# A change to a kernel

A Trainium2 kernel in Tile. Each change is traced through the code before it is run; then its result is given, and at the end why.

## The inputs

From the reference program:

~~~python
D_MODEL = 1024
BATCH = 1
SEQ = 2048
DEPTH = 1
DEC_BATCH = 1
DEC_SEQ = 64
PAST_LEN = 1024
CHUNK = 64
N_META = 16
EPS = 1e-6
F32 = jnp.float32
SSD_HEADS = 8
SSD_HEAD_DIM = 64
SSD_INNER = SSD_HEADS * SSD_HEAD_DIM
SSD_GROUPS = 2
SSD_STATE = 128
SSD_CONV = 4
SSD_CONV_DIM = SSD_INNER + 2 * SSD_GROUPS * SSD_STATE
SSD_IN = SSD_INNER + SSD_CONV_DIM + SSD_HEADS
RW_HEADS = 8
RW_HEAD_DIM = 64
RW_DIM = RW_HEADS * RW_HEAD_DIM
RW_DECAY_LORA = 64
RW_A_LORA = 64
RW_GATE_LORA = 128
RW_IN = 3 * RW_DIM + RW_DECAY_LORA + RW_A_LORA + RW_GATE_LORA
RW_GN_EPS = 64e-5
HG_HEADS = 4
HG_KEY = 128
HG_VAL = 128
HG_KDIM = HG_HEADS * HG_KEY
HG_VDIM = HG_HEADS * HG_VAL
HG_IN = 2 * HG_KDIM + 2 * HG_VDIM
D_MIX = SSD_INNER + RW_DIM + HG_VDIM
N_IN = SSD_IN + RW_IN + HG_IN
D_FF = -(-8 * D_MODEL // (3 * 256)) * 256
EXP_CLAMP = 60.0
kernel_name = 'hymba_ssd_rwkv7_hgrn2_stream_step'
~~~

The reference program's inputs, by name, type and shape:

~~~text
x_prompt: float32 [1, 2048, 1024]
x_sample: float32 [1, 64, 1024]
state_ssm: float32 [1, 1, 8, 64, 128]
state_conv: float32 [1, 1, 3, 1024]
state_rwkv: float32 [1, 1, 8, 64, 64]
state_shift: float32 [1, 1, 1792]
state_hgrn: float32 [1, 1, 4, 128, 128]
meta_tokens: float32 [16, 1024]
norm1_w: float32 [1, 1024]
w_in: float32 [1, 1024, 5384]
conv_w: float32 [1, 4, 1024]
conv_b: float32 [1, 1024]
dt_bias: float32 [1, 8]
a_log: float32 [1, 8]
d_skip: float32 [1, 8]
ssd_norm_w: float32 [1, 512]
rw_mu: float32 [1, 1792]
rw_w0: float32 [1, 512]
rw_w2: float32 [1, 64, 512]
rw_a0: float32 [1, 512]
rw_a2: float32 [1, 64, 512]
rw_g2: float32 [1, 128, 512]
rw_kk: float32 [1, 512]
rw_ka: float32 [1, 512]
rw_rk: float32 [1, 512]
rw_lnx_w: float32 [1, 512]
rw_lnx_b: float32 [1, 512]
hg_lb_logits: float32 [1, 512]
hg_norm_w: float32 [1, 512]
w_out: float32 [1, 1536, 1024]
norm2_w: float32 [1, 1024]
w_gate: float32 [1, 1024, 2816]
w_up: float32 [1, 1024, 2816]
w_down: float32 [1, 2816, 1024]
final_norm_w: float32 [1024]
~~~

## The kernel

This version passes the check below. Parts that the changes do not touch are left out, as marked.

~~~python
import math
from contextlib import ExitStack
import numpy as np
import concourse.bass as bass
import concourse.tile as tile
from concourse import mybir
F32 = mybir.dt.float32
F32R = mybir.dt.float32r
BF16 = mybir.dt.bfloat16
U8 = mybir.dt.uint8
AF = mybir.ActivationFunctionType
ALU = mybir.AluOpType
PSUM = bass.MemoryType.PSUM
DRAM = bass.MemoryType.DRAM
MUL, ADD, SUB, MAX, MIN = ALU.mult, ALU.add, ALU.subtract, ALU.max, ALU.min
P = 128
D = 1024
KD = D // P
DFF = 2816
NFF = DFF // P
NT = 17
LEN = [80] + [128] * 16
CHUNKS = [[0, 1, 2], [3, 4, 5], [6, 7, 8], [9, 10, 11], [12, 13, 14], [15, 16]]
BLOCKS = [[0, 1], [2, 3], [4, 5]]
EARLY = [[0, 1, 2], [3, 4, 5], [6, 7, 8]]
LATE = [[9, 10, 11, 12], [13, 14, 15, 16]]
GB, SB_ = 2, 3
RB, WB = 3, 5
HEAD = 4
EPS = 1e-6
CDEC = math.exp(-0.5)
CF = 2
GKS = 1
GLO = 3
URB = 6
RWX, HSX, HSD = 1.08, 1.03, 6.0
COL = 1 / 2360
AHEAD = 4
KOUT = [8, 9, 10, 11, 0, 1, 2, 3, 4, 5, 6, 7]
DB, UB = 1, 5
DSTEP = (-1, 2, 6, 9)
FW = 3
NH = 4
SWITCH = 18
PRE = 3
TAIL = 4
CW = 384
Z0, XBC0, DT0, RW0, HG0 = 0, 512, 1536, 1544, 3336
_CV = {}
_n = 0
for _name, _w in (
    ("convw", 32), ("convb", 8), ("ssdw", 4), ("mu", 14),
    ("kk", 4), ("ka", 4), ("rk", 4), ("lnw", 4), ("lnb", 4), ("lbl", 4), ("hgw", 4),
    ("shift0", 14), ("conv0", 24), ("wa0", 8), ("vmask", 1), ("smask", 1),
):
    _CV[_name] = (_n, _n + _w)
    _n += _w
NCV = _n
NCB = 24
def _bc(ap, dim, n):
    u = ap.unsqueeze(dim)
    shape = list(u.shape)
    shape[dim] = n
    return u.broadcast_to(shape)
def body(tc, A, O):
    nc = tc.nc
    V, S, G, T = nc.vector, nc.scalar, nc.gpsimd, nc.tensor
    sbs = BLOCKS
    last_tile = CHUNKS[sbs[-1][-1]][-1]
    es = ExitStack()
    def pool(st, name, bufs=1, **kw):
        return st.enter_context(tc.tile_pool(name=name, bufs=bufs, **kw))
    cst = pool(es, "cst")
    stA = ExitStack()
    mc = pool(stA, "mc", side="right")
    dram = pool(es, "scr", space=DRAM)
    uid = [0]
    def mk(p, shape, dt=F32, tag=None, bufs=None):
        uid[0] += 1
        kw = {} if bufs is None else {"bufs": bufs}
        return p.tile(list(shape), dt, tag=tag, name=f"{tag}_{uid[0]}", **kw)
    def const(name, shape, dt=F32, p=None):
        return (p or mc).tile(list(shape), dt, tag=name, name=name)
    def cload(name, shape, src=None, p=None):
        t = const(name, shape, p=p)
        nc.sync.dma_start(t, A[name] if src is None else src)
        return t
    def mm(out, lhsT, rhs, start, stop, more=False):
        return T.matmul(out, lhsT, rhs, start=start, stop=stop, skip_group_check=more)
    def in_turn(ins):
        for a, b in zip(ins, ins[1:]):
            tc.add_manual_dep(b.ins, a.ins.name, mybir.DependencyInfo(
                mybir.DependencyClass.NoSync, mybir.DependencyReason.DATA), reason="in turn")
    flat = lambda ap: ap.rearrange("p a b -> p (a b)")
    by = lambda ap, n: ap.rearrange("p (a b) -> p a b", b=n)
    h64 = lambda ap: by(ap, 64)
    ring = pool(es, "ring")
    gps = pool(es, "gps", space=PSUM)
    mx = pool(stA, "mx", side="right")
    mps = pool(stA, "mps", space=PSUM)
    dtp = pool(stA, "dtp", side="right")
    dst = mk(dtp, [P, CW], tag="dst", bufs=1)
    stX, stY, stE, stG = ExitStack(), ExitStack(), ExitStack(), ExitStack()
    gx = pool(stX, "gx", side="right")
    hp = [pool(stE, "h0", reuse_waits="tile"), pool(stG, "h1")]
    gp = pool(stG, "gp")
    hbuf = lambda i: [mk(hp[i], [P, KD, CW], F32R, tag=tag, bufs=1) for tag in ("hhi", "hlo")]
    def x_rows(t):
        if t == 0:
            return [(A["x_sample"], 0, 64), (A["meta"], 64, 16)]
        return [(A["x_prompt"][(t - 1) * P:t * P, :], 0, P)]
    def fetch(tiles):
        xs = []
        for t in tiles:
            xt = mk(gx, [P, D], tag="x", bufs=3)
            for src, r0, n in x_rows(t):
                nc.sync.dma_start(xt[r0:r0 + n], src)
            xs.append(xt)
        return xs
    def norm_rows(p, name, tag="nw"):
        w = mk(p, [P, D], tag=tag, bufs=1)
        nc.sync.dma_start(w, A[name].partition_broadcast(P))
        return w
    x0 = fetch(CHUNKS[sbs[0][0]][:1])
    nw1 = norm_rows(gx, "norm1")
    ident = cload("ident", [P, P], p=cst)
    cv = cload("cvec", [P, NCV])
    cb = cload("cbc", [P, NCB], A["cbc"].partition_broadcast(P))
    c = lambda n: cv[:, _CV[n][0]:_CV[n][1]]
    b4 = lambda ap: _bc(ap, 2, P)
    half = const("half", [P, 8], p=cst)
    G.memset(half, -0.5)
    epsk = const("epsk", [P, 1])
    G.memset(epsk, 1e-12)
    rmask = const("rmask", [P, 8, 64], BF16)
    G.memset(rmask, 1.0)
    G.memset(rmask[:, :, 0:1], 0.0)
    Pt = const("Pt", [P, 8, 65])
    G.memset(Pt[:, :, 0:1], 1.0)
    TT = const("TT", [P, 8, 64])
    G.memset(TT, 0.0)
    carry, scarry = const("carry", [P, 14]), const("scarry", [P, 14])
    ccarry, sccarry = const("ccarry", [P, 8, 3]), const("sccarry", [P, 8, 3])
    lb, oml, tmp4, mx4 = (const(n, [P, 4]) for n in ("lb", "oml", "tmp4", "mx4"))
    V.tensor_copy(mx4, c("lbl"))
    V.tensor_tensor(tmp4, c("lbl"), mx4, SUB)
    S.activation(tmp4, tmp4, AF.Exp)
    V.reciprocal(mx4, tmp4)
    V.tensor_tensor(tmp4, tmp4, mx4, MUL)
    V.tensor_tensor(lb, tmp4, tmp4, SUB)
    V.tensor_scalar(oml, lb, -1.0, 1.0, MUL, ADD)
    nea = const("nea", [P, 8])
    S.activation(nea, cb[:, 8:16], AF.Exp)
    V.tensor_scalar(nea, nea, -1.0, None, MUL)
    omu = const("omu", [P, 14])
    V.tensor_scalar(omu, c("mu"), -1.0, 1.0, MUL, ADD)
    cwh = const("cwh", [P, 40])
    V.tensor_scalar(cwh, cv[:, _CV["convw"][0]:_CV["convb"][1]], 0.5, None, MUL)
    kah = const("kah", [P, 4])
    V.tensor_scalar(kah, c("ka"), 0.5, None, MUL)
# ... lines 161 to 164 left out
    NG = {"rw": 14, "hg": 20, "ss": 12}
    scr = {(g, ci): dram.tile([P, len(CHUNKS[ci]), n, P], F32, tag=f"{g}{ci}", name=f"{g}{ci}")
           for g, n in NG.items() for ci in range(len(CHUNKS))}
    cscr = [dram.tile([len(ts), 8, P], F32, tag=f"cu{ci}", name=f"cu{ci}") for ci, ts in enumerate(CHUNKS)]
    yscr = [[dram.tile([P, 4, P], F32, tag=f"y{k}_{t}", name=f"y{k}_{t}") for t in range(NT)] for k in range(3)]
# ... lines 170 to 173 left out
    def load_unit(src):
# ... lines 175 to 180 left out
        raw = mk(ring, [P, 512], tag="raw", bufs=RB)
# ... lines 182 to 185 left out
        d = split[key] = dram.tile([P, 2, 512], F32, tag=f"w{units[0]}", name=f"w{units[0]}")
        nc.sync.dma_start(d, wt)
        return hi, lo
    def inv_rms(p, ss, n, w, mult, eps):
        V.tensor_scalar(ss[:n], ss[:n], mult, eps, MUL, ADD)
        rs = mk(p, [P, w], tag=f"rs{w}", bufs=2)
        G.tensor_tensor(rs[:n], ss[:n], half[:n, 0:w], ALU.pow)
        return rs
# ... lines 194 to 207 left out
    def transposed(h, k4, n, hi, lo, col, bank):
        pt = by(bank(), P)
        for k in range(4):
            T.transpose(pt[:, k, :n], h[:n, k * P:(k + 1) * P], ident[:n, :n])
        ho, lw = (x[:, 4 * k4:4 * k4 + 4, col:col + n] for x in (hi, lo))
        S.activation(ho, pt[:, :, :n], AF.Copy)
        V.tensor_tensor(lw, pt[:, :, :n], ho.bitcast(F32), SUB)
# ... lines 215 to 239 left out
        raw = mk(ring, [P, 512], tag="raw", bufs=RB)
# ... lines 241 to 251 left out
    class Chunk:
        def __init__(self, ci):
            self.ci, self.tiles = ci, CHUNKS[ci]
            self.lens = [LEN[t] for t in self.tiles]
            self.N = sum(self.lens)
            self.nt = len(self.tiles)
            self.offs = [sum(self.lens[:i]) for i in range(self.nt)]
            self.first = self.tiles[0] == 0
        def fetch(self):
            self.x = fetch(self.tiles)
# ... lines 262 to 271 left out
        def store(self, g, ct, st):
            d = scr[g, self.ci]
            if self.first:
                nc.sync.dma_start(d[:, 0, ct, 0:80], st[:, 0:80])
                nc.sync.dma_start(d[:, 1:, ct, :], by(st[:, 80:self.N], P))
            else:
                nc.sync.dma_start(d[:, :, ct, :], by(st[:, :self.N], P))
        def stage(self):
            return mk(gp, [P, CW], tag="stage", bufs=SB_)
        def rw(self, ct, ps):
            N = self.N
# ... lines 283 to 302 left out
        def hg(self, ct, ps):
            N = self.N
# ... lines 305 to 320 left out
        def rows(self, g, s0, w, fn):
            banks = yield from gemm_tm(w, self.hT, list(zip(self.offs, self.lens)))
            for j, (n, ps) in enumerate(zip(self.lens, banks)):
                for hf in range(2):
                    st = self.stage()[:, :256]
                    if n < P:
                        G.memset(st[64:], 0.0)
                    fn(st[:n], ps[:n, 256 * hf:256 * hf + 256])
                    nc.sync.dma_start(scr[g, self.ci][:, j, s0 + 2 * hf:s0 + 2 * hf + 2, :], by(st, P))
        def v(self):
            return self.rows("hg", 8, A["w_v"], lambda st, ps: S.activation(st, ps, AF.Copy))
        def z(self):
            def gate(st, ps):
                S.activation(st, ps, AF.Tanh, scale=0.5)
                V.scalar_tensor_tensor(st, st, 1.0, ps, ADD, MUL)
            return self.rows("ss", 8, A["w_z"], gate)
        def xb(self, ct, ps):
            N = self.N
            raw = mk(gp, [P, CW + 8], tag="graw", bufs=GB)
            if self.first:
                M = N + 3
                G.tensor_copy(raw[:, 0:3], by(c("conv0"), 3)[:, ct, :])
                G.memset(raw[:, 67:70], 0.0)
                S.activation(raw[:, 3:67], ps[:, 0:64], AF.Copy)
                S.activation(raw[:, 70:3 + M], ps[:, 64:N], AF.Copy)
                G.tensor_copy(sccarry[:, ct, :], raw[:, 64:67])
            else:
                M = N
                G.tensor_copy(raw[:, 0:3], ccarry[:, ct, :])
                S.activation(raw[:, 3:3 + N], ps[:, :N], AF.Copy)
            G.tensor_copy(ccarry[:, ct, :], raw[:, M:M + 3])
            cvt = mk(gp, [P, CW + 8], tag="gcv", bufs=GB)
            tap = lambda j: cwh[:, 8 * j + ct:8 * j + ct + 1]
            S.activation(cvt[:, :M], raw[:, 3:3 + M], AF.Identity, scale=tap(3), bias=tap(4))
            for j in range(3):
                V.scalar_tensor_tensor(cvt[:, :M], raw[:, j:j + M], tap(j), cvt[:, :M], MUL, ADD)
            st = self.stage()
            if self.first:
                S.activation(st[:, 0:64], cvt[:, 0:64], AF.Tanh)
                S.activation(st[:, 64:N], cvt[:, 67:M], AF.Tanh)
                V.scalar_tensor_tensor(st[:, 0:64], st[:, 0:64], 1.0, cvt[:, 0:64], ADD, MUL)
                V.scalar_tensor_tensor(st[:, 64:N], st[:, 64:N], 1.0, cvt[:, 67:M], ADD, MUL)
            else:
                S.activation(st[:, :N], cvt[:, :N], AF.Tanh)
                V.scalar_tensor_tensor(st[:, :N], st[:, :N], 1.0, cvt[:, :N], ADD, MUL)
            self.store("ss", ct, st)
        def dt(self, ps):
            N, nt = self.N, self.nt
            q0 = 32 * (self.ci % 2)
            st, idq = dst[q0:q0 + 16], ident[q0:q0 + 16, q0:q0 + 16]
            S.activation(st[:, :N], ps[:16, :N], AF.Copy)
            yield
            pt = by(gbank()[:, :48], 16)
            for j in range(nt):
                n, o = self.lens[j], self.offs[j]
                T.transpose(pt[:n, j, :], st[:, o:o + n], idq)
            sm = lambda tag: mk(gp, [P, 3, 8], tag=tag, bufs=1)[:, :nt]
            dx, ax, u, u2, pl = sm("dx"), sm("ax"), sm("du"), sm("du2"), sm("pl")
            bias = _bc(cb[:, 0:8], 1, nt)
            if self.first:
                G.memset(dx, 0.0)
                V.tensor_tensor(dx[:80, 0, :], pt[:80, 0, 0:8], cb[:80, 0:8], ADD)
                V.tensor_tensor(dx[:, 1:, :], pt[:, 1:nt, 0:8], bias[:, 1:], ADD)
                V.tensor_tensor(dx[:80, 0, :], pt[:80, 0, 8:16], dx[:80, 0, :], ADD)
                V.tensor_tensor(dx[:, 1:, :], pt[:, 1:nt, 8:16], dx[:, 1:, :], ADD)
            else:
                V.tensor_tensor(dx, pt[:, :nt, 0:8], bias, ADD)
                V.tensor_tensor(dx, pt[:, :nt, 8:16], dx, ADD)
            V.scalar_tensor_tensor(ax, dx, -1.0, dx, MUL, MAX)
            S.activation(ax, ax, AF.Exp, scale=-1.0)
            V.tensor_scalar(u, ax, 2.0, None, ADD)
            V.reciprocal(u, u)
            V.tensor_tensor(u, u, ax, MUL)
            V.tensor_tensor(u2, u, u, MUL)
            V.tensor_scalar(pl, u2, 1.0 / 15.0, None, MUL)
            for k in (13, 11, 9, 7, 5, 3):
                V.scalar_tensor_tensor(pl, pl, 1.0 / k, u2, ADD, MUL)
            V.scalar_tensor_tensor(pl, pl, 1.0, u, ADD, MUL)
            V.tensor_scalar(dx, dx, 0.0, None, MAX)
            res = mk(dtp, [P, 2, 3, 8], tag="dt", bufs=4)
            V.scalar_tensor_tensor(res[:, 0, :nt], pl, 2.0, dx, MUL, ADD)
            if self.first:
                V.tensor_scalar(res[:, 0, 0], res[:, 0, 0], c("vmask"), None, MUL)
            la = res[:, 1]
            V.tensor_tensor(la[:, :nt], res[:, 0, :nt], _bc(nea, 1, nt), MUL)
            j0 = 1 if self.first else 0
            yield
            p1 = gbank()[:, 0:72].rearrange("p (a j h) -> p a j h", a=3, h=8)
            mm(flat(p1[:, 0, j0:nt]), triu, flat(la[:, j0:nt]), True, True)
            mm(flat(p1[:, 1, j0:nt]), ones, flat(la[:, j0:nt]), True, True)
            if self.first:
                mm(p1[:, 0, 0], triu0, la[:, 0], True, True)
                mm(p1[:, 1, 0], blk1, la[:, 0], True, True)
                mm(p1[:, 2, 0], ones[0:64, :], la[0:64, 0], True, True)
            cu = mk(dtp, [P, 3, 8], tag="cu", bufs=4)
            ex = mk(dtp, [P, 3, 3, 8], tag="ex", bufs=4)
            V.tensor_copy(cu[:, :nt], p1[:, 0, :nt])
            V.tensor_copy(ex[:, 0, :nt], p1[:, 0, :nt])
            V.tensor_tensor(ex[:, 1, :nt], p1[:, 1, :nt], cu[:, :nt], SUB)
            V.tensor_copy(ex[:, 2, j0:nt], p1[:, 1, j0:nt])
            if self.first:
                V.tensor_copy(ex[:, 2, 0], p1[:, 2, 0])
            S.activation(ex[:, :, :nt], ex[:, :, :nt], AF.Exp)
            if self.first:
                V.tensor_scalar(ex[:, 0, 0], ex[:, 0, 0], c("smask"), None, MUL)
            yield
            pt = gbank()
            for j in range(nt):
                T.transpose(pt[:8, j * P:(j + 1) * P], cu[:, j], ident)
            S.activation(st[:8, :nt * P], pt[:8, :nt * P], AF.Copy)
            nc.sync.dma_start(cscr[self.ci].rearrange("j h i -> h j i"), by(st[:8, :nt * P], P))
            self.dtres, self.cu, self.ex = res, cu, ex
    chunk = {ci: Chunk(ci) for ci in sum(sbs, [])}
    first = chunk[sbs[0][0]]
    first.x = x0 + fetch(first.tiles[1:])
    def g1(cis, fn, w, cts, after=None):
        for ct in cts:
            banks = yield from gemm_cm(w[ct], [(chunk[ci].hT, chunk[ci].N) for ci in cis])
            for ci, ps in zip(cis, banks):
                getattr(chunk[ci], fn)(ct, ps)
            if after:
                after(ct)
    CB_ = 2
    cbank = lambda: mk(mps, [P, 512], tag="c", bufs=CB_)
    hbank = lambda: mk(mps, [P, 512], tag="h", bufs=1)
    ur = lambda: mk(mx, [P, 512], tag="ur", bufs=URB)
    us = lambda: mk(mx, [P, 512], tag="us", bufs=UB)
    b4k = lambda: mk(mx, [P, 1024], tag="b4k", bufs=3)
    def head_sums(x, y, s):
        V.tensor_tensor(s, x, y, MUL)
        hi, lo = ur().bitcast(F32R), ur().bitcast(F32R)
        S.activation(hi, s, AF.Copy)
        V.tensor_tensor(lo, s, hi.bitcast(F32), SUB)
        yield 2.0
        ps = cbank()
        mm(ps, blk1r, hi, True, False)
        mm(ps, blk1r, lo, False, True)
        return ps
    def rw_mixer(t):
        ci, j = where[t]
        n = LEN[t]
        rin = mk(mx, [P, 14, P], tag="rin", bufs=1)
        if t == 0:
            G.memset(rin[:, :, 80:], 0.0)
        nc.sync.dma_start(rin[:, :, :n], scr["rw", ci][:, j, :, :n])
        yield 8.0
        rv, kv, vt = rin[:, 0:4], rin[:, 4:8], rin[:, 8:12]
        S.activation(rin[0:64, 12], rin[0:64, 12], AF.Tanh)
        sg = mk(mx, [P, P], tag="sg", bufs=1)
        S.activation(sg, rin[:, 13], AF.Tanh, scale=0.5)
        V.tensor_scalar(sg, sg, 0.5, 0.5, MUL, ADD)
        yield 1.0
        pw, pa = cbank(), cbank()
        in_turn([mm(o[:, p * P:(p + 1) * P], wa2[r, p * P:(p + 1) * P], rin[r, 12], True, True)
                 for p in range(4) for r, o in ((slice(64, 128), pa), (slice(0, 64), pw))])
        cum = ur()
        for p in range(4):
            S.activation(by(cum, P)[:, p], by(pw, P)[:, p], AF.Tanh, scale=0.5, bias=wab[:, p:p + 1])
        V.tensor_scalar(cum, cum, 0.5, 0.5, MUL, ADD)
        if t == 0:
            G.memset(by(cum, P)[:, :, 80:], 0.0)
        a = by(ur(), P)
        for p in range(4):
            S.activation(a[:, p], by(pa, P)[:, p], AF.Tanh, scale=0.5, bias=wab[:, 4 + p:5 + p])
        yield 2.5
        V.tensor_tensor_scan(cum, flat(rmask), cum, 0.0, MUL, ADD)
        S.activation(Pt[:, :, 1:65], h64(cum), AF.Exp, scale=-CDEC)
        S.activation(cum, cum, AF.Exp, scale=CDEC)
        yield 1.0
        pi = h64(cum)
        kk = by(ur(), P)
        V.tensor_tensor(kk, kv, b4(c("kk")), MUL)
        kp = by(ur(), P)
        pss = yield from head_sums(flat(kk), flat(kk), flat(kp))
        S.activation(flat(kp), pss, AF.Ln, bias=epsk)
        S.activation(flat(kp), flat(kp), AF.Exp, scale=-0.5)
        yield 1.5
        V.tensor_tensor(kk, kk, kp, MUL)
        V.scalar_tensor_tensor(kp, a, -1.0, b4(kah), ADD, MUL)
        V.scalar_tensor_tensor(kp, kp, 1.0, kv, ADD, MUL)
        bv = mk(mx, [P, 4, P], tag="bv", bufs=1)
        V.tensor_tensor(bv, rv, b4(c("rk")), MUL)
        psb = yield from head_sums(flat(bv), flat(kp), flat(bv))
        V.tensor_tensor(bv, by(psb, P), vt, MUL)
        V.tensor_tensor(bv, bv, b4(c("lnb")), ADD)
        yield 1.5
        ptv = Pt.rearrange("p (a c) q -> p a c q", c=2)
        v5 = lambda ap: ap.rearrange("p a (c q) -> p a c q", q=64)
        V.tensor_tensor(v5(rv), v5(rv), ptv[:, :, :, 1:65], MUL)
        V.scalar_tensor_tensor(v5(kv), v5(kk), -1.0, ptv[:, :, :, 0:64], MUL, MUL)
        V.scalar_tensor_tensor(kk, a, 1.0, kk, ADD, MUL)
        BK = b4k().rearrange("p (a b c) -> p a b c", b=2, c=64)
        V.scalar_tensor_tensor(BK[:, :, 0, :], h64(flat(kk)), 0.5, pi, MUL, MUL)
        V.tensor_tensor(BK[:, :, 1, :], h64(flat(kp)), pi, MUL)
        yield 4.0
        L = mk(mx, [P, 2, 8, P], tag="L", bufs=1)
        for p2 in range(2):
            pb = cbank(), cbank()
            ins = []
            for i in range(4):
                p, cc = 2 * p2 + i // 2, i % 2
                for e in (1, 0):
                    r = slice(64 * e, 64 * e + 64)
                    ins.append(mm(pb[e][:, i * P:(i + 1) * P], flat(BK[r, 2 * p + cc, :, :]),
                                  rin[r, p:8:4, 64 * cc:64 * cc + 64], True, True))
            in_turn(ins)
            for e in range(2):
                V.tensor_tensor(L[:, e, 4 * p2:4 * p2 + 4, :], by(pb[e], P), _bc(rwmask, 1, 4), MUL)
            yield 2.0
        psc = dram.tile([2, 2, 8, 32, 32], F32, tag="psc", name=f"psc{t}", bufs=2)
        for d in range(2):
            for e in range(2):
                nc.sync.dma_start(psc[d, e].rearrange("q i t -> i q t"),
                            L[32 * d:32 * d + 32, e, :, RWA + 32 * d:RWA + 32 * d + 32])
        bk3 = BK.rearrange("p a b c -> p a (b c)")
        V.tensor_tensor(bk3, bk3, Pt[:, :, 64:65].broadcast_to([P, 8, P]), MUL)
        pc = mk(mx, [P, 8], tag="pc", bufs=1)
        V.tensor_copy(pc, Pt[:, :, 64])
        yield 2.0
        Up = b4k().rearrange("p (a b) -> p a b", b=32)
        Xp = mk(mx, [P, 8, 32], tag="Xp", bufs=1)
        tp = mk(mx, [P, 128], tag="tp", bufs=1)
        for g in range(4):
            nc.sync.dma_start(flat(Up[32 * g:32 * g + 32]), psc.rearrange("d e q i t -> (d e q) (i t)"))
        G.tensor_copy(Xp, xinit)
        tbk = by(b4k(), P)
        for q in range(2):
            pb = cbank()
            for i in range(4):
                T.transpose(pb[:, i * P:(i + 1) * P], flat(BK[:, 4 * q + i]), ident)
            S.activation(tbk[:, 4 * q:4 * q + 4, :], by(pb, P), AF.Copy)
            yield 1.0
        Z = b4k().rearrange("p (c h q) -> p c h q", c=2, q=64)
        G.memset(Z[0:64], 0.0)
        pv = cbank()
        for p in range(4):
            T.transpose(pv[:, p * P:(p + 1) * P], vt[:, p], ident)
        for cc in range(2):
            S.activation(flat(Z[64:128, cc]), pv[64 * cc:64 * cc + 64, :], AF.Copy)
        for q in range(31):
            m, w = q // 4 + 1, 31 - q
            tv = by(tp[:, 0:m * w], w)
            V.tensor_tensor(tv, _bc(Xp[:, 0:m, q], 2, w), _bc(Up[:, q, q + 1:32], 1, m), MUL)
            V.tensor_tensor(Xp[:, 0:m, q + 1:32], Xp[:, 0:m, q + 1:32], tv, ADD)
            if q % 4 == 3:
                yield 3.5
        yield 1.0
        psx = dram.tile([32, 32, 32], F32, tag="psx", name=f"psx{t}", bufs=2)
        for g in range(4):
            nc.sync.dma_start(psx.rearrange("q (m g) t -> g q m t", g=4)[g], Xp[32 * g:32 * g + 32])
        for d in range(2):
            for e in range(2):
                q0, r = 16 * d + 8 * e, slice(64 * e + 32 * d, 64 * e + 32 * d + 32)
                nc.sync.dma_start(TT[r, :, 32 * d:32 * d + 32], psx[q0:q0 + 8].rearrange("q i t -> i q t"))
        XA, XT = ur(), ur()
        nc.sync.dma_start(by(XA[0:32], 32), psx[0:16].rearrange("q i t -> i q t"))
        yield 6.0
        V.transpose(XT[0:32], XA[0:32])
        yield 1.0
        py = cbank()
        up = [slice(64 * e, 64 * e + 32) for e in range(2)]
        dn = [slice(64 * e + 32, 64 * e + 64) for e in range(2)]
        for q in range(8):
            for e in range(2):
                mm(py[dn[e], q * 32:(q + 1) * 32], L[0:32, e, q, RWA + 32:RWA + 64], by(XT[0:32], 32)[:, 8 * e + q], True, True)
        V.tensor_copy(XA[dn[0], 0:256], py[dn[0], 0:256])
        S.activation(XA[dn[1], 0:256], py[dn[1], 0:256], AF.Copy)
        yield 1.0
        px = cbank()
        for q in range(8):
            for e in range(2):
                mm(px[up[e], q * 32:(q + 1) * 32], XA[dn[e], q * 32:(q + 1) * 32], TT[dn[e], q, 32:64], True, True)
        V.tensor_copy(TT[up[0], :, 32:64], by(px[up[0], 0:256], 32))
        S.activation(TT[up[1], :, 32:64], by(px[up[1], 0:256], 32), AF.Copy)
        yield 1.0
        half_ = [slice(64 * e, 64 * e + 64) for e in range(2)]
        hd = [(p, e) for p in range(4) for e in range(2)]
        zc = lambda cc, p, e: Z[:, cc, 2 * p + e, :]
        before = []
        for cc in range(2):
            if t == 0 and cc == 1:
                state[0] = mk(mx, [P, 4, P], tag="Srw", bufs=3)
                G.memset(state[0], 0.0)
            Srw = state[0]
            before.append(Srw)
            pr = cbank()
            o = lambda p, e: pr[half_[e], p * 64:(p + 1) * 64]
            for p, e in hd:
                mm(o(p, e), kv[half_[e], p, half_[cc]], Srw[half_[e], p, half_[e]], p == 0, False)
            for p, e in hd:
                mm(o(p, e), L[:, e, 2 * p + cc, RWA:RWA + 64], zc(cc, p, e), False, p == 3)
            new = state[0] = mk(mx, [P, 4, P], tag="Srw", bufs=3)
            G.tensor_tensor(new, Srw, _bc(pc[:, cc:8:2], 2, P), MUL)
            RH = ur()
            V.tensor_copy(RH[:, 0:128], pr[:, 0:128])
            S.activation(RH[:, 128:256], pr[:, 128:256], AF.Copy)
            yield 1.0
            pz = cbank()
            o = lambda p, e: pz[half_[e], p * 64:(p + 1) * 64]
            for p, e in hd:
                mm(o(p, e), TT[half_[e], 2 * p + cc, :], RH[half_[e], p * 64:(p + 1) * 64], True, True)
            V.tensor_copy(Z[0:64, cc, 0:8:2, :], h64(pz[0:64, 0:256]))
            S.activation(Z[0:64, cc, 1:8:2, :], h64(pz[64:128, 0:256]), AF.Copy)
            yield 1.0
            pd = cbank()
            o = lambda p, e: pd[half_[e], p * 64:(p + 1) * 64]
            ins = [mm(o(p, e), tbk[:, 2 * p + cc, half_[e]], zc(cc, p, e), True, True) for p, e in hd]
            for e in range(2):
                r = half_[e]
                V.tensor_tensor(new[r, :, r], h64(pd[r, 0:256]), new[r, :, r], ADD)
            if t == 0 and cc == 0:
                for e in range(2):
                    r = half_[e]
                    G.dma_start(O["s_rwkv"][r], new[r, :, r])
            yield 1.0
        po = mk(mps, [P, 512], tag="po", bufs=1)
        in_turn(ins[-1:] + [mm(po[half_[cc], p * P:(p + 1) * P], rv[:, p, half_[cc]], before[cc][:, p, :], p == 0, False)
                            for p in range(4) for cc in range(2)] + [
            mm(po[half_[cc], h * 64:(h + 1) * 64], L[:, h % 2, h // 2 * 2 + cc, 64 - RWA:128 - RWA], Z[:, cc, h, :], False, h == 7)
            for h in range(8) for cc in range(2)])
        yield 1.0
        if t == last_tile:
            for e in range(2):
                r = half_[e]
                G.dma_start(O["p_rwkv"][r], state[0][r, :, r])
        streams.append(Stream(rw_tail(t, po, sg, bv), RWX))
    def rw_tail(t, po, sg, bv):
        of = ur()
        os_ = h64(of)
        S.activation(of, po, AF.Copy)
        stt = mk(mx, [P, 8, 6], tag="bst", bufs=1)
        ag = mk(mx, [P, 8, 2], tag="bag", bufs=1)
        for h in range(8):
            V.bn_stats(stt[:, h, :], os_[:, h, :])
        for h in range(8):
            V.bn_aggr(ag[:, h, :], stt[:, h, :])
        rs, rs2 = mk(mx, [P, 8], tag="rs8", bufs=1), mk(mx, [P, 8], tag="rs8b", bufs=1)
        V.tensor_scalar(rs, ag[:, :, 1], 64e-5, None, ADD)
        G.tensor_tensor(rs2, rs, half, ALU.pow)
        V.tensor_tensor(os_, os_, ag[:, :, 0:1].broadcast_to([P, 8, 64]), SUB)
        V.tensor_tensor(os_, os_, _bc(rs2, 2, 64), MUL)
        yield 6.0
        ptr = by(cbank(), P)
        for p in range(4):
            T.transpose(ptr[:, p, :], of[:, p * P:(p + 1) * P], ident)
        pg = by(cbank(), P)
        for p in range(4):
            mm(pg[:, p, :], g2[:, p * P:(p + 1) * P], sg, True, True)
        ys = by(ur(), P)
        V.tensor_tensor(ys, ptr, b4(c("lnw")), MUL)
        V.tensor_tensor(ys, ys, bv, ADD)
        V.tensor_tensor(ys, pg, ys, MUL)
        G.dma_start(yscr[1][t], ys)
        done.add((1, t))
        yield 0.0
    def hg_mixer(t):
        ci, j = where[t]
        n = LEN[t]
        hin = mk(mx, [P, 20, P], tag="hin", bufs=1)
        src = scr["hg", ci][:, j]
        if t == 0:
            G.memset(hin[:, 0:4, 80:], 0.0)
            G.memset(hin[:, 4:8, 80:], 1.0)
            G.memset(hin[:, 12:20, 80:], 0.0)
            for a, b, m in ((0, 8, n), (8, 12, P), (12, 20, n)):
                nc.sync.dma_start(hin[:, a:b, :m], src[:, a:b, :m])
        else:
            nc.sync.dma_start(hin, src)
        Q, F, vi, gate, K = (hin[:, 4 * i:4 * i + 4] for i in range(5))
        yield
        At = mk(mx, [P, 4, P], tag="At", bufs=1)
        def key_sums(x, y, s, hi, lo):
            shape = list(x.shape)
            s_, n = s, s.shape[1]
            if len(shape) == 4:
                s_ = s.rearrange("p (g a b) -> p g a b", a=2, b=2)
            elif len(shape) == 3:
                s_ = s.rearrange("p (a b) -> p a b", b=shape[2])
            V.tensor_tensor(s_, x, y, MUL)
            hi, lo = hi.bitcast(F32R), lo.bitcast(F32R)
            S.activation(hi, s, AF.Copy)
            (G if GKS else V).tensor_tensor(lo, s, hi.bitcast(F32), SUB)
            yield
            pb = hbank()[:, :n]
            mm(pb, onesr, hi, True, False)
            mm(pb, onesr, lo, False, True)
            return pb
        p0 = yield from key_sums(K, Q, flat(At), us(), us())
        V.tensor_tensor(At, by(p0, P), _bc(ident, 1, 4), MUL)
        V.tensor_tensor(Q, Q, F, MUL)
        yield
        tot = F
        b = 1
        while b <= 64:
            if b < 64 or t != 0:
                if b == 1:
                    kq = [x.rearrange("p h (m two) -> p h m two", two=2) for x in (K, Q, At)]
                    s1, hl1 = us(), us()
                    p1 = yield from key_sums(kq[0][:, :, :, 0], kq[1][:, :, :, 1], s1[:, 0:256], hl1[:, 0:256], hl1[:, 256:512])
                    mk1 = hgm[:, 0, :].rearrange("p (m two) -> p m two", two=2)[:, :, 1]
                    V.copy_predicated(kq[2][:, :, :, 1], _bc(mk1, 1, 4), by(p1, 64))
                elif b == 2:
                    kq = [x.rearrange("p h (m four) -> p (h m) four", four=4) for x in (K, Q)]
                    p2 = yield from key_sums(_bc(kq[0][:, :, 0:2], 3, 2), _bc(kq[1][:, :, 2:4], 2, 2), us(), us(), us())
                    p2 = p2.rearrange("p (h m a b) -> p h m a b", h=4, a=2, b=2)
                    a4 = At.rearrange("p h (m four) -> p h m four", four=4)
                    for jj in range(2):
                        mk2 = hgm[:, 1 + jj, :].rearrange("p (m four) -> p m four", four=4)
                        for h in range(4):
                            V.copy_predicated(a4[:, h, :, 2:4], mk2[:, :, 2:4], p2[:, h, :, jj, :])
                elif b <= 8:
                    pl = by(hbank(), P)
                    for h in range(4):
                        mm(pl[:, h, :], K[:, h, :], Q[:, h, :], True, True)
                    if b < 8:
                        V.copy_predicated(At, _bc(hgm[:, 3, :], 1, 4), pl)
                else:
                    for h in range(4):
                        for r0 in range(0, P, 2 * b):
                            mm(pl[r0:r0 + b, h, r0 + b:r0 + 2 * b], K[:, h, r0:r0 + b], Q[:, h, r0 + b:r0 + 2 * b], True, True)
                nb = 64 // b
                qv = Q.rearrange("p h (n two b) -> p (h n) two b", two=2, b=b)
                kv = K.rearrange("p h (n two b) -> p (h n) two b", two=2, b=b)
                tv = tot.rearrange("p h (n two) -> p (h n) two", two=2)
                V.tensor_tensor(qv[:, :, 1, :], qv[:, :, 1, :], tv[:, :, 0:1].broadcast_to([P, 4 * nb, b]), MUL)
                V.tensor_tensor(kv[:, :, 0, :], kv[:, :, 0, :], tv[:, :, 1:2].broadcast_to([P, 4 * nb, b]), MUL)
                nt_ = mk(mx, [P, 4, nb], tag=f"tot{nb}", bufs=1)
                V.tensor_tensor(flat(nt_), tv[:, :, 0], tv[:, :, 1], MUL)
                tot = nt_
                if b < 8:
                    yield
            b *= 2
        V.copy_predicated(At, _bc(hgm[:, 4 if t else 5, :], 1, 4), pl)
        yield
        pk = hbank()
        for h in range(4):
            T.transpose(pk[:, h * P:(h + 1) * P], K[:, h, :], ident)
        Kt = F
        S.activation(flat(Kt), pk, AF.Copy)
        if t == 0:
            G.memset(Q[:, :, 64:], 0.0)
        yield
        po = hbank()
        for h in range(4):
            o = po[:, h * P:(h + 1) * P]
            mm(o, At[:, h, :], vi[:, h], True, False)
            mm(o, Q[:, h, :], Shg[:, h, :], False, True)
        ss = mk(mx, [P, 4], tag="hss", bufs=1)
        yt = Q
        S.activation(flat(yt), po, AF.Copy)
        for h in range(4):
            S.activation(At[:, h], yt[:, h], AF.Square, accum_out=ss[:, h:h + 1])
        rs = inv_rms(mx, ss, P, 4, 1.0 / P, EPS)
        yield
        segs = [(0, P, tot[:, :, 0:1])] if t else [(0, 64, tot[:, :, 0:1]), (64, P, None)]
        for si, (r0, r1, tt) in enumerate(segs):
            pd = by(hbank(), P)
            for h in range(4):
                mm(pd[:, h, :], Kt[r0:r1, h, :], vi[r0:r1, h], True, True)
            if tt is not None:
                V.tensor_tensor(Shg, Shg, tt.broadcast_to([P, 4, P]), MUL)
                V.tensor_tensor(Shg, pd, Shg, ADD)
            else:
                V.tensor_copy(Shg, pd)
            if t == 0 and si == 0:
                G.dma_start(O["s_hgrn"].rearrange("h k v -> k h v"), Shg)
        if t == last_tile:
            G.dma_start(O["p_hgrn"].rearrange("h k v -> k h v"), Shg)
        for h in range(4):
            S.activation(yt[:, h], yt[:, h], AF.Copy, scale=rs[:, h:h + 1])
        yield
        pt = by(hbank(), P)
        for h in range(4):
            T.transpose(pt[:, h, :], yt[:, h], ident)
        V.tensor_tensor(gate, gate, b4(hgwh), MUL)
        V.tensor_tensor(K, pt, gate, MUL)
        G.dma_start(yscr[2][t], K)
        done.add((2, t))
    def ss_mixer(t):
        ci, j = where[t]
        n = LEN[t]
        sin = mk(mx, [P, 12, P], tag="sin", bufs=1)
        src = scr["ss", ci][:, j]
        if t == 0:
            G.memset(sin[:, 0:8, 80:], 0.0)
            nc.sync.dma_start(sin[:, 0:8, :n], src[:, 0:8, :n])
            nc.sync.dma_start(sin[:, 8:12], src[:, 8:12])
        else:
            nc.sync.dma_start(sin, src)
        x, Bm, Cm, z = sin[:, 0:4], sin[:, 4:6], sin[:, 6:8], sin[:, 8:12]
        ch = chunk[ci]
        dt, cu = ch.dtres[:, 0, j], ch.cu[:, j]
        ex = [ch.ex[:, i, j] for i in range(3)]
        sm = lambda tag, w=8: mk(mx, [P, w], tag=tag, bufs=1)
        tri = triu if t else triu0
        dec = mk(mx, [P, 8, P], tag="dec", bufs=DB)
        nc.sync.dma_start(flat(dec), cscr[ci][j:j + 1].rearrange("o h i -> o (h i)").partition_broadcast(P))
        for h in range(8):
            S.activation(dec[:, h, :], dec[:, h, :], AF.Relu, scale=-1.0, bias=cu[:, h:h + 1])
        S.activation(dec, dec, AF.Exp, scale=-1.0)
        M2 = [dec[:, 0:4], dec[:, 4:8]]
        yield
        pcb = hbank()
        for g in range(2):
            mm(pcb[:, g * P:(g + 1) * P], Bm[:, g], Cm[:, g], True, True)
        for g in range(2):
            T.transpose(pcb[:, 256 + g * P:256 + (g + 1) * P], Bm[:, g], ident)
        cB_ = us()
        cbm = by(cB_[:, 0:256], P)
        V.tensor_tensor(cbm, by(pcb[:, 0:256], P), _bc(tri, 1, 2), MUL)
        Bt = cB_[:, 256:512]
        S.activation(Bt, pcb[:, 256:512], AF.Copy)
        for g in range(2):
            V.tensor_tensor(M2[g], M2[g], _bc(cbm[:, g, :], 1, 4), MUL)
        yield
        px = hbank()
        for q in range(4):
            T.transpose(px[:, q * P:(q + 1) * P], x[:, q], ident)
        xdt = flat(x)
        V.tensor_tensor(h64(xdt), h64(px), _bc(dt, 2, 64), MUL)
        yb = us()
        V.tensor_tensor(h64(yb), h64(px), _bc(cb[:, 16:24], 2, 64), MUL)
        xw = us()
        V.tensor_tensor(h64(xw), h64(xdt), _bc(ex[1], 2, 64), MUL)
        yield
        pY = hbank()
        for h in range(8):
            for r in (slice(0, 64), slice(64, 128)):
                mm(pY[r, h * 64:(h + 1) * 64], M2[h // 4][:, h % 4, r], xdt[:, h * 64:(h + 1) * 64], True, True)
        V.tensor_tensor(yb, pY, yb, ADD)
        yield
        pI = hbank()
        for g in range(2):
            mm(pI[:, g * 256:(g + 1) * 256], Cm[:, g], Sss[:, g * 256:(g + 1) * 256], True, True)
        yi = flat(M2[0])
        V.tensor_tensor(h64(yi), h64(pI), _bc(ex[0], 2, 64), MUL)
        V.tensor_tensor(yb, yb, yi, ADD)
        yield
        segs = [(0, P, True)] if t else [(0, 64, True), (64, P, False)]
        for si, (r0, r1, carry_) in enumerate(segs):
            pS = hbank()
            for g in range(2):
                mm(pS[:, g * 256:(g + 1) * 256], Bt[r0:r1, g * P:(g + 1) * P], xw[r0:r1, g * 256:(g + 1) * 256], True, True)
            if carry_:
                V.tensor_tensor(h64(Sss), h64(Sss), _bc(ex[2], 2, 64), MUL)
                V.tensor_tensor(Sss, pS, Sss, ADD)
            else:
                V.tensor_copy(Sss, pS)
            if t == 0 and si == 0:
                G.dma_start(O["s_ssm"], Sss)
        if t == last_tile:
            G.dma_start(O["p_ssm"], Sss)
        yield
        V.tensor_tensor(yb, flat(z), yb, MUL)
        ss = sm("sss", 2)
        for g in range(2):
            S.activation(yi[:, g * 256:(g + 1) * 256], yb[:, g * 256:(g + 1) * 256], AF.Square, accum_out=ss[:, g:g + 1])
        rs = inv_rms(mx, ss, P, 2, 1.0 / 256, 4 * EPS)
        for g in range(2):
            S.activation(yb[:, g * 256:(g + 1) * 256], yb[:, g * 256:(g + 1) * 256], AF.Copy, scale=rs[:, g:g + 1])
        yield
        pt = by(hbank(), P)
        for q in range(4):
            T.transpose(pt[:, q, :], yb[:, q * P:(q + 1) * P], ident)
        ys = M2[1]
        V.tensor_tensor(ys, pt, b4(c("ssdw")), MUL)
        G.dma_start(yscr[0][t], ys)
        done.add((0, t))
    def hs_mixer(t):
        live = [hg_mixer(t), ss_mixer(t)]
        while live:
            live = [g for g in live if next(g, g) is not g]
            yield HSD
    streams, done = [], set()
    ready = {"rw": [], "hs": []}
    now = [0.0]
    class Stream:
        def __init__(self, gen, scale):
            self.gen, self.scale, self.t, self.live = gen, scale, now[0], True
        def step(self):
            d = next(self.gen, None)
            if d is None:
                self.live = False
            else:
                self.t = max(self.t, now[0] - 1.0) + d * self.scale
    def mixers(kind, fn):
        for t in range(last_tile + 1):
            while t not in ready[kind]:
                yield 0.5
            yield from fn(t)
    def weave(*gens):
        gens = list(gens)
        while gens:
            for g in list(gens):
                d = next(g, None)
                if d is None:
                    gens.remove(g)
                else:
                    yield d
    def flow(gen):
        for cost in gen:
            now[0] += cost
            for s in list(streams):
                while s.live and s.t <= now[0]:
                    s.step()
            streams[:] = [s for s in streams if s.live]
    def drain(keys):
        while not all(k in done for k in keys):
            for s in list(streams):
                s.step()
            streams[:] = [s for s in streams if s.live]
    ALLY = lambda tiles: [(k, t) for k in range(3) for t in tiles]
    RWA = 64
    flow(first.load())
    triu = cload("triu", [P, P])
    triu0 = cload("triu0", [P, P])
    wa2 = cload("wa2", [P, 512])
    g2 = cload("g2", [P, 512])
    hgm = const("hgm", [P, 6, P], U8)
    raw8 = by(mk(mx, [P, 1024], tag="b4k", bufs=3), P)
    nc.sync.dma_start(raw8[:, 0:6], A["hgmask"])
    nc.sync.dma_start(raw8[:, 6], A["blk1"])
# ... lines 943 to 978 left out
            def after(ct):
                if ct in DSTEP:
                    for d in dts:
                        next(d, None)
# ... lines 983 to 1009 left out
    def squares(p, xt, n, hf, s2):
        dump = mk(p, [P, 512], tag="w2k", bufs=4)
        S.activation(dump[:n], xt[:, hf * 512:hf * 512 + 512], AF.Square, accum_out=s2[:n, hf:hf + 1])
# ... lines 1013 to 1024 left out
    class Ffn:
        def __init__(self, tiles):
            self.tiles, self.W = tiles, FW * P
            self.due = self.ya = None
            self.nt = len(tiles)
            self.lens = [P if t else 64 for t in tiles]
            self.N = sum(self.lens)
            self.offs = [sum(self.lens[:i]) for i in range(self.nt)]
        def w2k(self):
            return mk(self.fp, [P, 512], tag="w2k", bufs=4)
        def hl(self, p, tag, n, bufs=1):
            return [mk(p, [P, n, self.W], F32R, tag=tag + x, bufs=bufs) for x in ("hi", "lo")]
        def rows(self, m, hl, k0, yr=None):
            for i, t in enumerate(self.tiles):
                yr = yr or mk(yp[0], [P, 4, P], tag="yr", bufs=2)
                nc.sync.dma_start(yr, yscr[m][t])
                hi, lo = (x[:, k0:k0 + 4, i * P:i * P + P] for x in hl)
                S.activation(hi, yr, AF.Copy)
                V.tensor_tensor(lo, yr, hi.bitcast(F32), SUB)
                yr = None
        def start(self):
            yr = mk(yp[0], [P, 4, P], tag="yr", bufs=2)
            self.y3 = self.hl(yp[0], "y3", 4)
            self.rows(2, self.y3, 0, yr)
        def more_rows(self):
            self.ya = hbuf(0)
            for m in range(2):
                self.rows(m, self.ya, 4 * m)
# ... lines 1053 to 1059 left out
            def residual():
                self.acc = mk(fp, [P, self.nt, D], tag="acc", bufs=1)
                for i, t in enumerate(tiles):
                    nc.sync.dma_start(self.acc[:self.lens[i], i, :], x_rows(t)[0][0])
                return self.acc
            def scaled(i):
                hs[i] = self.w2k(), self.w2k()
                rms_scaled(fp, acc[:, i, :], self.lens[i], nw, hs[i], s2[i])
            def add(i):
                n = self.lens[i]
                V.tensor_tensor(acc[:n, i, cs], banks[i][:n], acc[:n, i, cs], ADD)
            def mms(i, k, wh, wl):
                yh, yl = (ya[0][:, k], ya[1][:, k]) if k < 8 else (y3[0][:, k - 8], y3[1][:, k - 8])
                ti = slice(i * P, i * P + P)
                mm(banks[i], yh[:, ti], wh, k == KOUT[0], False)
                mm(banks[i], yh[:, ti], wl, False, False)
                mm(banks[i], yl[:, ti], wh, False, k == KOUT[-1])
# ... lines 1077 to 1112 left out
        def ffn(self, fa, fb):
            NS = slice(0, self.N)
# ... lines 1115 to 1129 left out
        def rest(self):
            f0, mhi, mlo = self.due
            fw = norm_rows(self.fp, "fw")
            wds = [self.down_units(f0, hf) for hf in range(2)]
            for i in range(self.nt):
                for hf in range(2):
                    self.down_tile(i, hf, mhi, mlo, wds[hf])
                    yield 3 * CF * 512 * COL
                self.final(i, fw)
        def down(self, f0, mhi, mlo):
            for hf in range(2):
                wds = self.down_units(f0, hf)
                for i in range(self.nt):
                    self.down_tile(i, hf, mhi, mlo, wds)
                    yield 3 * CF * 512 * COL
        def down_units(self, f0, hf):
            return [load_unit(A["w_down"][f * P:(f + 1) * P, hf * 512:hf * 512 + 512]) for f in range(f0, f0 + CF)]
# ... lines 1147 to 1155 left out
        def final(self, i, fw):
            t, n = self.tiles[i], self.lens[i]
            final_norm(self.fp, self.acc[:n, i, :], t, n, fw, G)
# ... lines 1159 to 1161 left out
    def first_rows():
        yp.append(pool(stY, "fy", side="right", reuse_waits="tile"))
        drain(ALLY(EARLY[0]))
        fs[0].start()
# ... lines 1166 to 1181 left out
    def t_sums(key, q, queue):
        def ld(n):
            r = mk(ring, [P, 512], tag="raw", bufs=RB)
            queue.dma_start(r, q[n])
            return r
        def st(n, r):
            d = tdram[key, n] = dram.tile([P, 512], F32, tag=f"{key}{n}", name=f"{key}{n}")
            G.dma_start(d, r)
# ... lines 1190 to 1200 left out
    def quarters(key, kk):
        if key in ("w_gate", "w_up"):
            return [A[key][2 * kk + f][:, h * 512:h * 512 + 512] for h in range(2) for f in range(2)]
        if key == "wo":
            k = kk // 2 * 4 + kk % 2
            return [A["w_out"][d, k + 2 * h] for h in range(2) for d in range(2)]
        return [A["w_down"][(2 * kk + h) * P:(2 * kk + h + 1) * P, d * 512:d * 512 + 512] for h in range(2) for d in range(2)]
    def prep_sums():
        for key, kks in (("wo", (4, 5, 0, 1, 2, 3)), ("w_gate", range(PRE)), ("w_up", range(PRE))):
            for kk in kks:
                t_sums(f"{key}{kk}", quarters(key, kk), nc.sync)
                yield 35.0
    def parts(raw):
        wt = mk(ring, [P, 2, 512], F32, tag="w", bufs=WB)
        hi, lo = wt[:, 0].bitcast(F32R), wt[:, 1].bitcast(F32R)
        S.activation(hi, raw, AF.Copy)
        V.tensor_tensor(lo, raw, wt[:, 0], SUB)
        return hi, lo
    def b_part(key, kk, n):
        if n[0] == "b":
            return load_unit(quarters(key, kk)[("b11", "b12", "b21", "b22").index(n)])
        raw = mk(ring, [P, 512], tag="raw", bufs=RB)
        nc.sync.dma_start(raw, tdram[f"{key}{kk}", n])
        return parts(raw)
    PRODS = [("a11", "b11", 0, True, (0, 0)), ("s3", "t3", 1, True, (1, 1)), ("s2", "t2", 0, False, (1, 0)),
# ... lines 1226 to 1235 left out
            def mms(j, kk, op, wu):
                (ah, al), (wh, wl) = op, wu
                js = slice(j * P, j * P + P)
                mm(ps[j], ah[:, js], wh, fresh and kk == order[0], False, not fresh)
                mm(ps[j], ah[:, js], wl, False, False, not fresh)
                mm(ps[j], al[:, js], wh, False, kk == order[-1], not fresh)
# ... lines 1242 to 1263 left out
    def op_tile(tag="op"):
        if tag == "op":
            opn[0] += 1
            p, tag, bufs = (lq, "op", 3) if opn[0] % 4 else (lqx, "opx", 1)
        else:
            p, bufs = lqa, 3
        o = mk(p, [P, 2, 4, 512], F32, tag=tag, bufs=bufs)
        return o[:, 0].bitcast(F32R), o[:, 1].bitcast(F32R)
    def to_parts(hi, lo, src):
        S.activation(hi, src, AF.Copy)
        V.tensor_tensor(lo, src, hi.bitcast(F32), SUB)
    tile_of = lambda h, j: LATE[h][j]
    xs2 = [[dram.tile([P, D], F32, tag=f"xs{h}{j}", name=f"xs{h}{j}") for j in range(NH)] for h in range(2)]
    streams += [Stream(mixers("rw", rw_mixer), RWX), Stream(mixers("hs", hs_mixer), HSX)]
    flow(projection())
    stG.close()
# ... lines 1280 to 1328 left out
    def scaled(h, j):
        hs[h, j] = [mk(lo_, [P, 512], tag="w2k", bufs=4) for _ in range(2)]
        rms_scaled(lo_, acc[h][j], P, nw, hs[h, j])
        G.dma_start(xs2[h][j], acc[h][j])
    def turned(h, j, k4):
        pt = by(ybank(), P)
        for k in range(4):
            T.transpose(pt[:, k, :], hs[h, j][k4][:, k * P:(k + 1) * P], ident)
        return pt
    hop = {}
    def second_rows(a):
        if a == "s1":
            for j in range(2):
                scaled(1, j)
# ... lines 1343 to 1378 left out
    msc = {(n, g): dram.tile([P, 4, 512], F32, tag=f"m{n}{g}", name=f"m{n}{g}") for n, *_ in PRODS for g in range(3)}
    def columns(key, i):
        q = dict(zip(("b11", "b12", "b21", "b22"), quarters(key, i)))
        raw = {}
# ... lines 1383 to 1392 left out
        def prod(ps, a, b, first=True):
            hi, lo = parts(raw[b]) if b in raw else b_part(key, i, b)
            ah, al = hop[a]
            for k in range(4):
                wh, wl = (x[:, k * P:(k + 1) * P] for x in (hi, lo))
                mm(ps, wh, ah[:, k], first and k == 0, False, not first)
                mm(ps, wh, al[:, k], False, False, not first)
                mm(ps, wl, ah[:, k], False, k == 3, not first)
        def copy(tag, ps, bufs):
            r = mk(lc if tag[1] == "2" else lp, [P, 512], tag=tag, bufs=bufs)
            with tc.high_priority() if i < PRE else ExitStack():
                S.activation(r, ps, AF.Copy)
            return r
# ... lines 1406 to 1443 left out
        def __init__(self, i):
            self.i, self.gens, self.out = i, [columns("w_gate", i), columns("w_up", i)], [None, None]
        def step(self):
            for n, g in enumerate(self.gens):
                try:
                    next(g)
                except StopIteration as e:
                    self.out[n] = e.value
# ... lines 1452 to 1484 left out
    def m_group(name, kks):
        n = len(kks)
        hi, lo = op_tile()
        for a in range(0, n, 2):
            w = min(2, n - a)
            raw = mk(lm, [P, 2, 512], tag="mraw", bufs=3)
            nc.sync.dma_start(raw[:, :w], msc[name, kks[0] // 4][:, a:a + w])
            to_parts(hi[:, a:a + w], lo[:, a:a + w], raw[:, :w])
        return [(hi[:, i], lo[:, i]) for i in range(n)]
    ahead_ = m_group("a11", range(4))
    sq = [mk(l2, [P, 2], tag="sq", bufs=NH) for _ in range(NH)]
    def rows_done(a):
        for j in range(NH):
            if a == "s1":
                final_norm(l2, acc[1][j], tile_of(1, j), P, fw, G)
            elif a == "a12":
                squares(l2, acc[0][j], P, 0, sq[j])
# ... lines 1502 to 1511 left out
def _chan(a):
    a = a.reshape(-1, a.shape[-1] // P, P)
    return a.transpose(2, 0, 1).reshape(P, -1)
def _cm_units(w, cols):
    w = w[:, cols[0]:cols[1]]
    n = w.shape[1] // P
    return np.ascontiguousarray(w.reshape(KD, P, n, P).transpose(2, 1, 0, 3).reshape(n, P, KD * P))
def _tm_units(w, ku, kt=KD):
    n = w.shape[1]
    return np.ascontiguousarray(w.reshape(kt // ku, ku, P, n).transpose(0, 2, 1, 3).reshape(kt // ku, P, ku * n))
def prep(inp):
    g = {k: np.asarray(v) for k, v in inp.items()}
    f4 = np.float32
    A = {}
# ... lines 1526 to 1573 left out
OUTS = {
# ... lines 1575 to 1578 left out
def post(r):
    def states(p):
        ssm = r[p + "_ssm"].reshape(P, 8, 64).transpose(1, 2, 0)
        conv = r[p + "_conv"].transpose(2, 1, 0).reshape(3, 1024)
        rw = r[p + "_rwkv"].reshape(2, 64, 4, 64).transpose(2, 0, 3, 1).reshape(8, 64, 64)
        sh = r[p + "_shift"].transpose(1, 0).reshape(1792)
        return tuple(np.ascontiguousarray(a)[None, None] for a in (ssm, conv, rw, sh, r[p + "_hgrn"]))
    return (r["y_prompt"][None], r["y_sample"][None]) + states("p") + states("s")
def kernel(**inputs):
# ... lines 1588 to 1591 left out
    A = {n: nc.dram_tensor("in_" + n, a.shape, mybir.dt.from_np(a.dtype), kind="ExternalInput").ap()
         for n, a in arrays.items()}
    O = {n: nc.dram_tensor("out_" + n, s, F32, kind="ExternalOutput").ap() for n, s in OUTS.items()}
# ... lines 1595 to 1599 left out
~~~

## The check

Each version is built for the chip and then run in the instruction-level simulator with its race detector on. The run must end, and the outputs must be finite and agree with the reference within bounds. A version can fail by a data race, a semaphore race, a deadlock, NaN or inf, wrong values, a read of memory that it has not written, or a refusal by the build. The simulator fills memory that was never written with NaN and refuses most reads of bytes that still belong to an earlier tile. Tile gives a tile its slot at its first write; tiles of one tag take their slots in the order in which the code first writes them, while other ready work may be reordered; a deadlock over slots is found when the kernel is built. The race detector takes semaphore waits and drains, with what follows from them, as order. Queue order serves between TensorE's matmuls and transposes, except in the row-tile case below; on another engine it does not order a compute instruction's write after an earlier compute instruction's read, whatever the distance. It also counts as data races, when nothing orders them, two engines on one PSUM bank and 32-partition quadrant, reads included; two matmuls from different row tiles of one tiling mode into one bank and quadrant; and two Pool instructions in which different Q7 cores both read or both write the same 16 partitions, the cores being counted from each operand's start partition. A wait on an engine's compute instruction covers its earlier compute instructions. Most reads of SBUF or PSUM bytes last written under another tensor's name are refused, padding included.

## Change 1, to the kernel above

~~~diff
--- before.py
+++ after.py
@@ -33,7 +33,7 @@
 GKS = 1
 GLO = 3
 URB = 6
-RWX, HSX, HSD = 1.08, 1.03, 6.0
+RWX, HSX, HSD = 1.06, 1.03, 5.6
 COL = 1 / 2360
 AHEAD = 4
 KOUT = [8, 9, 10, 11, 0, 1, 2, 3, 4, 5, 6, 7]
@@ -463,7 +463,7 @@
         if t == 0:
             G.memset(rin[:, :, 80:], 0.0)
         nc.sync.dma_start(rin[:, :, :n], scr["rw", ci][:, j, :, :n])
-        yield 8.0
+        yield 10.0
         rv, kv, vt = rin[:, 0:4], rin[:, 4:8], rin[:, 8:12]
         S.activation(rin[0:64, 12], rin[0:64, 12], AF.Tanh)
         sg = mk(mx, [P, P], tag="sg", bufs=1)
@@ -557,13 +557,14 @@
             T.transpose(pv[:, p * P:(p + 1) * P], vt[:, p], ident)
         for cc in range(2):
             S.activation(flat(Z[64:128, cc]), pv[64 * cc:64 * cc + 64, :], AF.Copy)
+        yield 3.5
         for q in range(31):
             m, w = q // 4 + 1, 31 - q
             tv = by(tp[:, 0:m * w], w)
             V.tensor_tensor(tv, _bc(Xp[:, 0:m, q], 2, w), _bc(Up[:, q, q + 1:32], 1, m), MUL)
             V.tensor_tensor(Xp[:, 0:m, q + 1:32], Xp[:, 0:m, q + 1:32], tv, ADD)
             if q % 4 == 3:
-                yield 3.5
+                yield 3.0
         yield 1.0
         psx = dram.tile([32, 32, 32], F32, tag="psx", name=f"psx{t}", bufs=2)
         for g in range(4):
@@ -574,7 +575,7 @@
                 nc.sync.dma_start(TT[r, :, 32 * d:32 * d + 32], psx[q0:q0 + 8].rearrange("q i t -> i q t"))
         XA, XT = ur(), ur()
         nc.sync.dma_start(by(XA[0:32], 32), psx[0:16].rearrange("q i t -> i q t"))
-        yield 6.0
+        yield 7.0
         V.transpose(XT[0:32], XA[0:32])
         yield 1.0
         py = cbank()
@@ -688,6 +689,7 @@
             nc.sync.dma_start(hin, src)
         Q, F, vi, gate, K = (hin[:, 4 * i:4 * i + 4] for i in range(5))
         yield
+        yield
         At = mk(mx, [P, 4, P], tag="At", bufs=1)
         def key_sums(x, y, s, hi, lo):
             shape = list(x.shape)
@@ -815,6 +817,8 @@
         tri = triu if t else triu0
         dec = mk(mx, [P, 8, P], tag="dec", bufs=DB)
         nc.sync.dma_start(flat(dec), cscr[ci][j:j + 1].rearrange("o h i -> o (h i)").partition_broadcast(P))
+        yield
+        yield
         for h in range(8):
             S.activation(dec[:, h, :], dec[:, h, :], AF.Relu, scale=-1.0, bias=cu[:, h:h + 1])
         S.activation(dec, dec, AF.Exp, scale=-1.0)
~~~

### Trace

1. Hunks in order.
- Constants: RWX 1.08 to 1.06, HSD 6.0 to 5.6; these scale the stream clock only.
- `rw_mixer`: the yield after the `rin` load goes 8.0 to 10.0; a `yield 3.5` is added after the `Z` copies; the yield in the q loop goes 3.5 to 3.0; the one before `V.transpose(XT...)` goes 6.0 to 7.0. Tags around them: rin, b4k, Xp, tp, ur, c.
- `hg_mixer`: one extra `yield` after the `hin` load. Later tags: At, us (5 slots), h (1 bank).
- `ss_mixer`: two extra `yield`s after the `dec` load, before the Relu loop. Tags: sin, dec, us, h.
No operand, shape or engine changes.

2. Does the new yield in `rw_mixer` strand a slot? At that point Up, tbk and Z hold the three b4k slots, and BK has been read by the transposes before `Z` is first written. Other `ur` and `c` users are `rw_tail` and the next steps of the same code. The `pv` bank was already read by the two `S.activation(flat(Z[64:128, cc]), ...)` lines ahead of the yield. The tail takes `ur` and `c` tiles, with Z, Up and Xp in other tags, and at the yield this mixer keeps no `c` bank or `ur` tile that the tail would need back: pi (cum) and kp were last read in building BK. No cycle arises from this place.

3. The hs pair is stepped strictly: `live = [g for g in live if next(g, g) is not g]`, hg first, then ss, one segment each per pass. Their relative alignment is therefore fixed, whatever HSD is. hg moves by one pass and ss by two, so ss is one pass later against hg than before.

4. Segments of hg after the change, t=0: 1 load; 2 empty; 3 first key_sums, us a1 (hi), a2 (lo); 4 `mm(pb, ...)` reads a1, a2; 5 b=1, a3 (s1), a4 (hl1); 6 bank, reads a4; 7 b=2, `us(), us(), us()` = a5 (s), a6 (hi), a7 (lo); 8 `pb = hbank()[:, :n]`, matmuls on a6 and a7; 9 b=4; and so on.

5. Segments of ss: 1 loads; 2 empty; 3 Relu, Exp; 4 pcb and `cB_ = us()`; 5 px, yb, xw; 6 pY; 7 pI; 8 pS, reading Bt (inside cB_) and xw; 9 norm; 10 output transpose, reading yb.

6. Order of first writes in tag us: a1 a2 | cB | a3 a4 | yb xw | a5 a6 a7. Slots: a1, a2 and cB take three, a3 and a4 take the other two, yb and xw reuse a1's and a2's (read in pass 4). At pass 7, a3 and a4 are done (pass 6). cB, yb and xw are live, so two slots are free: a5 and a6 take them. a7 finds none. a5 cannot free first: `tensor_tensor(lo, s, hi.bitcast(F32), SUB)` reads s while writing a7. a6 is read by that same line and by the matmul.

7. So what can release a slot for a7? yb is last read in pass 10. cB and xw are last read by `mm(pS[:, ...], Bt[...], xw[...], True, True)` in pass 8 of ss. Can that matmul be scheduled ahead of a7? It needs the single h bank.

8. Order of first writes in tag h: pI (ss 7), pb (hg 8), pS (ss 8). pS must wait for pb to be released. pb is released after `mm(pb, onesr, lo, False, True)` and the copy_predicated reads of it. That matmul reads lo, which is a7. Chain: a7 waits for cB or xw; these wait for the pS matmuls; pS waits for pb's bank; pb waits for a7. The cycle is closed.

9. Question: did the same six-tile demand exist before, making the count wrong? Before, a5 to a7 came in pass 6 of hg with cB, yb and xw (passes 2 and 3) also live, so a7 waited as well. But pS was in pass 6 of ss and pb in pass 7 of hg: h order was pI, pS, pb. pS needed only Bt, xw and the bank after pI, none of them tied to a7, so it ran, released cB and xw, and a7 followed. The one-pass slip swaps pS and pb, and that was the only exit.

10. Remaining places: `dec` and `sin` are single-slot, written and read in one generator; delaying their readers loses no ordering. `hin` likewise. cost constants only shift streams, and `drain` waits on `done`.

11. Weighing: the slot cycle between us and h is met at tile 0 and does not depend on timing, since code order fixes both tags. Nothing else found comes earlier. The forecast is a deadlock over slots, found when the kernel is built.

Verdict before the run: it deadlocks (chance of passing: 4 in 100).

### Result

The version deadlocked.

~~~text
DeadlockException: Deadlock detected!
Tile dec_826_6179 (needed by I-6180, InstDMACopy from kernel.py::819) is waiting for a slot of tag 'dec' of pool 'mx' (bufs=1); all of that tag's slots are held by dec_655_4925.
Tile hin_824_6175 (needed by I-6176, InstDMACopy from kernel.py::689) is waiting for a slot of tag 'hin' of pool 'mx' (bufs=1); all of that tag's slots are held by hin_653_4914.
Tile us_733_5388 (needed by I-5391, InstTensorTensor from kernel.py::704) is waiting for a slot of tag 'us' of pool 'mx' (bufs=5); all of that tag's slots are held by us_702_5183, us_712_5243, us_713_5245, us_731_5386, us_732_5387.
Tile sin_990_7455 (needed by I-7456, InstDMACopy from kernel.py::811) is waiting for a slot of tag 'sin' of pool 'mx' (bufs=1); all of that tag's slots are held by sin_825_6177.
Tile h_738_5466 (needed by I-5467, InstMatmult from kernel.py::89) is waiting for a slot of tag 'h' of pool 'mps' (bufs=1); all of that tag's slots are held by h_736_5451.
Tile raw_2102_15418 (needed by I-15419, InstDMACopy from kernel.py::182) is waiting for a slot of tag 'raw' of pool 'ring' (bufs=3); all of that tag's slots are held by raw_2090_15297, raw_2093_15324, raw_2096_15351.
Tile dx_1746_12827 (needed by I-12832, InstTensorTensor from kernel.py::387) is waiting for a slot of tag 'dx' of pool 'gp' (bufs=1); all of that tag's slots are held by dx_1739_12799.
Tile dt_1744_12821 (needed by I-12822, InstTensorScalarPtr from kernel.py::401) is waiting for a slot of tag 'dt' of pool 'dtp' (bufs=4); all of that tag's slots are held by dt_1004_7567, dt_1011_7596, dt_238_1952, dt_245_1982.
Tile w_1839_13534 (needed by I-13535, InstDMACopy from kernel.py::179) is waiting for a slot of tag 'w' of pool 'ring' (bufs=5); all of that tag's slots are held by w_1812_13277, w_1813_13311, w_1824_13377, w_1828_13418, w_1833_13455.
If the tiles on a line above must be live at the same time, raise bufs= for their tag or give some of them another tag.
[cut]
~~~

## Trying a fix

Steps 3 to 8 found it: `us_733_5388` is a7, blocked by cB (`us_702_5183`), yb and xw (`us_712_5243`, `us_713_5245`), a5 and a6; `h_738_5466` is pS, behind pb `h_736_5451`. The second added `ss_mixer` yield must go; matching it in `hg_mixer` would lengthen every tile. The message is cut.

~~~diff
--- before.py
+++ after.py
@@ -819,5 +819,4 @@
         nc.sync.dma_start(flat(dec), cscr[ci][j:j + 1].rearrange("o h i -> o (h i)").partition_broadcast(P))
         yield
-        yield
         for h in range(8):
             S.activation(dec[:, h, :], dec[:, h, :], AF.Relu, scale=-1.0, bias=cu[:, h:h + 1])
~~~

Both generators now slip one pass, so `us` and `h` regain the old first-write order: pS precedes pb and frees cB and xw for a7. `hs_mixer` counts 14 passes of 5.6, 78.4, against 13 of 6.0, 78. The `rw_mixer` costs sum to 76 times 1.06 against 73 times 1.08, slightly later per tile; a slot cycle with the projection or the tail could hide there. That drift is small, so a pass is likely. Chance of passing: 84 in 100.

The patched version passed the check.

The pass bears out the cause; the patched version was not run on a chip. The patch cures the fault and gives up one of the two passes between the `dec` load and the Relu loop. "must go" is too strong: by the code, one more `yield` in `hg_mixer` restores the same alignment, at one more pass per tile on the stream clock. The remaining hunks were run only together.

## Why change 1 failed

The rule, stated with the check, is that tiles of one tag are first written in code order, so the code alone decides whether `pS` or `pb` takes the single `h` bank first. Before the change, `pS` came in pass 6 and `pb` in pass 7, and that order let `cB_` and `xw` go. The patched version keeps it, one pass later, though it still wants six `us` tiles for five slots.

On a chip. The build stops while the instructions are being ordered, so no program exists and nothing reaches a chip.

The trace in hindsight. The forecast was right. Step 6 found the `us` tile without a slot, and steps 8 and 9 decided the case by showing that `pS` and `pb` swap places in tag `h`. The message does not print the tile index, but its numbers agree with step 11's "met at tile 0": they rise by 11 from `hin_653_4914` to `dec_655_4925`, as the memsets and split loads of tile 0 require, and only by 4 from `hin_824_6175` to `dec_826_6179`. Step 2 named no second fault, and the pass of the patched version, which keeps the new `yield 3.5` in `rw_mixer`, agrees with it.

To carry over. When `yield`s are added to generators stepped in lockstep that share slot tags, write out the new first-write order of every shared tag and check that no tile waits for a slot whose release depends, through any other slot or bank, on that same tile.
